# A change to a kernel

A Trainium2 kernel in raw Bass. Each change is traced through the code before it is run; then its result is given, and at the end why.

## The inputs

From the reference program:

~~~python
D_MODEL = 1024
BATCH = 1
SEQ = 128
DEPTH = 2
DEC_BATCH = 1
DEC_SEQ = 512
PAST_LEN = 128
GRID_W = 64
ROPE_BASE = 10000.0
NORM_EPS = 1e-6
NEG_INF = -1e30
QBLOCK = 128
N_BRANCH = 4
BRANCH_W = 256
RET_H = 4
RET_DK = 64
RET_DV = 64
RET_CHUNK = 128
WIN_HQ = 4
WIN_HKV = 2
WIN_HD = 64
WINDOW = 128
WIN_BLOCK = 128
DIFF_H = 4
DIFF_D = 32
DIFF_DV = 2 * DIFF_D
MLA_H = 4
MLA_NOPE = 64
MLA_ROPE = 32
MLA_V = 64
MLA_QRANK = 256
MLA_KVRANK = 128
D_FF = 2816
CONV_W = 3
IN_SPLITS = (RET_H * RET_DK, RET_H * RET_DK, RET_H * RET_DV, RET_H * RET_DV, WIN_HQ * WIN_HD, WIN_HKV * WIN_HD, WIN_HKV * WIN_HD, DIFF_H * 2 * DIFF_D, DIFF_H * 2 * DIFF_D, DIFF_H * DIFF_DV, MLA_QRANK, MLA_KVRANK, MLA_ROPE)
IN_WIDTH = sum(IN_SPLITS)
kernel_name = 'hybrid_diffusion_step'
~~~

The reference program's inputs, by name, type and shape:

~~~text
x_prompt: float32 [1, 128, 1024]
x_sample: float32 [1, 512, 1024]
state_ret: float32 [1, 2, 2, 4, 64, 64]
cache_win_k: float32 [1, 2, 128, 2, 64]
cache_win_v: float32 [1, 2, 128, 2, 64]
cache_diff_k: float32 [1, 2, 128, 4, 64]
cache_diff_v: float32 [1, 2, 128, 4, 64]
cache_mla_ckv: float32 [1, 2, 128, 128]
cache_mla_krope: float32 [1, 2, 128, 32]
c: float32 [1, 1024]
c_ctx: float32 [1024]
w_mod: float32 [2, 1024, 6144]
b_mod: float32 [2, 6144]
g_mix: float32 [2, 1024]
w_in: float32 [2, 1024, 2720]
ret_decay: float32 [2, 2, 4]
win_sink: float32 [2, 4]
diff_lambda: float32 [2, 4, 32]
g_diff: float32 [2, 64]
g_mla_q: float32 [2, 256]
w_mla_uq: float32 [2, 256, 384]
g_mla_kv: float32 [2, 128]
w_mla_ukv: float32 [2, 128, 512]
w_branch: float32 [2, 4, 256, 1024]
w_gate: float32 [2, 1024, 4096]
b_gate: float32 [2, 4096]
w_out: float32 [2, 1024, 1024]
g_ffn: float32 [2, 1024]
w_up: float32 [2, 1024, 5632]
b_up: float32 [2, 5632]
w_conv: float32 [2, 3, 5632]
b_conv: float32 [2, 5632]
w_down: float32 [2, 2816, 1024]
g_final: float32 [1024]
~~~

## The kernel

This version passes the check below. Parts that the changes do not touch are left out, as marked.

~~~python
import math
from contextlib import ExitStack
import numpy as np
import concourse.bass as bass
from concourse import mybir
F32 = mybir.dt.float32
F32R = mybir.dt.float32r
ACT = mybir.ActivationFunctionType
ALU = mybir.AluOpType
AX = mybir.AxisListType
P = 128
D = 1024
KD = D // P
DEPTH = 2
CTX = 128
LAT = 512
TOK = CTX + LAT
T = TOK // P
NL = LAT // P
HALF = TOK // 2
PAST = 128
KEYS = TOK + PAST
# ... lines 23 to 26 left out
FFT = D_FF // P
BW = 256
IN_W = 2720
NB = 4
SCALES = {1: 64 ** -0.5, 2: 32 ** -0.5, 3: 96 ** -0.5}
BANK = 512
PADDED = TOK + 2
# ... lines 34 to 39 left out
ACT_SLOTS = 10
# ... lines 41 to 55 left out
    at, where = 0, {}
    for name, n in CONST_COLS.items():
        where[name] = (at, n)
# ... lines 59 to 61 left out
    where, n = const_at()
# ... lines 63 to 88 left out
MOD_ORDER = [i for p in range(4) for i in (p, p + 4)] + list(range(8, 24))
PAIR_AT = {(g, dh, kh): 4 * g + 2 * dh + kh for g in range(2) for dh in range(2) for kh in range(2)}
def weight_units(li):
    mod = iter(MOD_ORDER[8 if li else 0:])
# ... lines 93 to 115 left out
PARTS = (slice(0, CUT), slice(CUT, TOK))
# ... lines 117 to 132 left out
HOME = unit_homes()
# ... lines 134 to 164 left out
N_MAPS, N_HEADS = len(MAPS), len(HEADS)
EARLY = 10
DIRECT_MOD = 14
def fill_order(br):
    n, at = br - 1, (8, 14, 18)[br - 1]
    gate = lambda c: ("gate", 16 * n + c)
    branch = lambda c: ("branch", 16 * n + c)
    mod, row = (lambda k: ("mod", at + k)), (lambda k: ("mod_row", at + k))
# ... lines 173 to 181 left out
    for k, where in enumerate((5, 13, 21, 29) if br == 2 else (5, 13, 21, 29, 35, 41)):
# ... lines 183 to 194 left out
FILL_BANK = {("gate", c): 7 for c in list(range(EARLY)) + [16]}
for br in (1, 2, 3):
    for q, item in enumerate(item for step in FILL[br] for item in step):
        FILL_BANK[item] = (7, 5)[(q + (br == 2)) % 2]
# ... lines 199 to 215 left out
def build(nc, a, outs):
    (y_prompt, y_sample, o_state, o_win_k, o_win_v, o_diff_k, o_diff_v, o_ckv, o_krope) = outs
    where, n_const = const_at()
    ctx = ExitStack()
    with ctx:
        slab = nc.alloc_sbuf_tensor("slab", [P, (nc.sbuf_usable_end - 1344) // 4], F32)
        top = [1536]
        def at(name, shape, dtype=F32, offset=None):
            size = int(np.prod(shape[1:])) * 4
            if offset is None:
                offset = top[0]
                top[0] += (size + 31) // 32 * 32
            assert offset + size <= nc.sbuf_usable_end - 64, (name, offset + size)
            return nc.alloc_sbuf_tensor_at(name, shape, dtype, offset=offset)
# ... lines 230 to 236 left out
        CONST = top[0]
# ... lines 238 to 243 left out
        mod = at("mod", [P, 48, 2])
# ... lines 245 to 258 left out
        g_mq = at("g_mq", [P, BW])
        g_mkv = at("g_mkv", [P, P])
        st5 = at("st5", [P, 4, 20])
# ... lines 262 to 268 stand in the diff
        z5 = at("z5", [P, T, 160], offset=FM + 12288)
        sq_q = at("sq_q", [P, T, BW], offset=FM + 15488)
        z_mq = at("z_mq", [P, T, 384], offset=Z1)
        v_mla = at("v_mla", [P, T + 1, BW], offset=Z0 + T * 160 * 4)
        rope_tmp = {1: at("rope1", [P, NL, 384], offset=TMP), 2: at("rope2", [P, NL, 512], offset=PR),
                    3: at("rope3", [P, NL, 4, 32], offset=TMP), 4: at("rope4", [P, NL, 1, 32], offset=FM + 20608)}
        dprod = at("dprod", [P, 2, 32], offset=TMP + 4096)
        decay_f = at("decay_f", [P, 4, P], offset=TMP)
        decay_b = at("decay_b", [P, 4, P], offset=TMP + 2048)
        probs = at("probs", [P, 4, TOK], offset=PR)
        probs_x = at("probs_x", [P, 2, TOK], offset=FM + 15488)
        probs_t = at("probs_t", [P, 2, T, P], offset=PTR)
        probs_u = {br: at(f"probs_u{br}", [P, 2, T, P], offset=o) for br, o in ((1, FM + 11264), (2, Z0), (3, Z1))}
        o_sq = at("o_sq", [P, 2, TOK], offset=Z0 + 5120)
        o_rms = at("o_rms", [P, 2, TOK], offset=PTR)
# ... lines 284 to 286 left out
        ret_g = at("ret_g", [P, 2, TOK], offset=PTR)
        sq_kv = at("sq_kv", [P, T, P], offset=PTR)
        rqk = at("rqk", [P, 4, TOK], offset=FM)
        dmask = at("dmask", [P, 4, P], offset=FM + 10240)
        qdec = at("qdec", [P, 4, P], offset=FM + 12288)
        kd = at("kd", [P, 2, 8, 64], offset=FM + 14336)
        states = at("states", [P, 2, NL, 2, 64], offset=FM + 18432)
# ... lines 294 to 296 left out
        wq_t, wk_t = at("wq_t", [P, 2, TOK], offset=FM), at("wk_t", [P, 2, KEYS], offset=FM + 5120)
        dq_t, dk_t = at("dq_t", [P, 2, TOK], offset=FM), at("dk_t", [P, 2, KEYS], offset=FM + 5120)
        mq_t, mk_t = at("mq_t", [P, 4, TOK], offset=FM), at("mk_t", [P, 4, KEYS], offset=FM + 10240)
        cq_t, ckv_t = at("cq_t", [P, 2, TOK], offset=PR), at("ckv_t", [P, KEYS], offset=PR + 5120)
# ... lines 301 to 309 stand in the diff
        sig = at("sig", [P, 2, TOK], offset=BASE + 57344)
        w_hi.append(at("w_hi_up", [P, 2048], F32R, offset=BASE + 40960))
        w_lo.append(at("w_lo_up", [P, 2048], F32R, offset=BASE + 49152))
        raw += [at(f"raw_early{i}", [P, 2048], offset=BASE + o) for i, o in enumerate((40960, 49152, 0, 8192))]
        o3_hi, o3_lo = at("o3_hi", [P, 2, TOK], F32R, offset=OTR), at("o3_lo", [P, 2, TOK], F32R, offset=OR)
        w3_hi, w3_lo = at("w3_hi", [P, 2, D], F32R, offset=BASE + 49152), at("w3_lo", [P, 2, D], F32R, offset=OTR + 5120)
        w2_hi = [at(f"w2_hi{i}", [P, 2, 256], F32R, offset=o) for i, o in
                 enumerate((CONST + 4 * where["mprev"][0], CONST + 4 * where["mprev"][0] + 2048, CONST + 4 * where["c16"][0], Z0))]
# ... lines 318 to 323 stand in the diff
        xn0 = at("xn0", [P, T, D], offset=BASE + 20480)
        xn = at("xn", [P, 2, D], offset=BASE + 57344)
        hn = at("hn", [P, 2, D], offset=BASE + 65536)
# ... lines 327 to 336 stand in the diff
        usig = at("usig", [P, PADDED], offset=FB + 15456)
        act = at("act", [P, PADDED], offset=FB + 18048)
        y_tm = at("y_tm", [P, T, D], offset=BASE + 57344)
        g_fin = at("g_fin", [P, D], offset=H_HI)
        crow = at("crow", [16, P], offset=BASE + 16384)
        def c(name, lo=0, hi=None):
            s, n = where[name]
            return const[:, s + lo:s + (n if hi is None else hi)]
        ident = c("ident")
        ps = ctx.enter_context(nc.psum_tensor("ps", [P, 8 * BANK], F32))
        def state_of(r, n):
            return state0[:, r] if n == (0, NL - 1)[r] else states[:, r, n]
        def bank(b, lo=0, hi=BANK):
            return ps[:, b * BANK + lo:b * BANK + hi]
        def mod_col(i):
            return FILL_BANK[("mod", i)] * BANK
# ... lines 353 to 360 left out
        def row_cols(t):
            return slice(t * P, t * P + P)
# ... lines 363 to 366 left out
        BMOD, GMIX, GFFN, BGATE, BUP, BCONV, GDIFF, WCONV = 0, 48, 56, 64, 96, 140, 184, (185, 229, 273)
        class Signal:
            def __init__(self, name, per_layer=1):
                self.sem, self.per = ctx.enter_context(nc.semaphore(name)), per_layer
# ... lines 371 to 387 left out
        branch_loaded = Signal("branch_loaded", 16 * NB)
        x_stored, x_loaded = Signal("x_stored", 16), Signal("x_loaded", 16 * T)
        g_mm, g_out = Signal("gate_chunk_product", 48), Signal("gate_chunk_ready", 48)
        b_mm, b_read, acc_sum = Signal("branch_chunk_product", 48), Signal("branch_chunk_gated", 48), Signal("gated_sum", 32)
# ... lines 392 to 409 left out
        pv_mm, oev_done = Signal("pv_product", N_HEADS // 2), Signal("heads_out", 3 * T)
        prep_in, prep_act, prep_done = Signal("mla_sums", 2), Signal("mla_by_scalar", 4), Signal("mla_normed")
        MLA_ITEMS = 4 + 1 + T + 2 + 4 + (T + 1) + 4
        mla_mm, mla_done = Signal("mla_product", MLA_ITEMS), Signal("mla_ready", MLA_ITEMS)
        gate_mm, br_mm, gate_sig, gate_read = (Signal(n, 8) for n in ("gate_product", "branch_product", "gate_tanh", "gate_read"))
# ... lines 415 to 420 stand in the diff
        grow_t, grow_c, rows_saved, grow_in = Signal("gate_rows_turned"), Signal("gate_rows_copied"), Signal("gate_rows_saved", 16), Signal("gate_rows_loaded", 64)
        pads_done = Signal("pads_zeroed")
        up_mm, up_done = Signal("up_product", FFT), Signal("up_ready", FFT)
        cv_done, sg_done, af_done = Signal("conv_ready", FFT), Signal("mlp_sigmoid", FFT), Signal("mlp_product", FFT)
        ah_done, al_done = Signal("act_high", FFT), Signal("act_ready", FFT)
# ... lines 426 to 430 left out
        vstep, vstart = Signal("vector_step"), Signal("vector_start")
        def counts(li):
            def now(sig, k):
                assert k > 0
                return li * sig.per + k
# ... lines 436 to 442 left out
        def query(br, t, h, m):
            cols = slice(t * P, t * P + P)
# ... lines 445 to 484 left out
        TAIL = 6 * BANK + 256
# ... lines 486 to 650 left out
        def _(pe):
# ... lines 652 to 660 left out
            for li in range(DEPTH):
# ... lines 662 to 673 left out
                def product3(outs2, w_hl, w_at, x_hl, x_at, first, final):
                    for q, (wi, xi) in enumerate(((0, 0), (0, 1), (1, 0))):
                        for out, at_ in zip(outs2, x_at):
                            ins = mm(out, w_at(w_hl[wi]), at_(x_hl[xi]), start=first and q == 0, stop=final and q == 2)
                    return ins
# ... lines 679 to 740 left out
                def first_product(turns):
                    n = G_COLS[0][1]
                    w_hl = [None, None]
# ... lines 744 to 760 left out
                def in_product(g, between=None, behind=()):
                    n, base = G_COLS[g][1], Z_BASE[g]
                    for half in range(2):
                        if (g, half) == (0, 0):
                            pe.wait_ge(lo_vec.sem, 1)
                            w_hl = [w[part_slot(li, 0)][:].rearrange("p (k n) -> p k n", k=4) for w in (w_hi, w_lo)]
                        else:
                            w_hl = split_unit("in", (g, half))
# ... lines 769 to 816 left out
                def gate_chunk(q, ks=range(KD)):
                    n, m, half = chunk_at(q)
                    w_hl = split_unit("gate", (n, m // 2))
                    cols = slice(half * HALF, half * HALF + HALF)
                    for k in ks:
                        last = product3([bank(FILL_BANK[("gate", q)], 0, HALF)], w_hl, lambda w: w[:, k, m % 2 * P:(m % 2 + 1) * P], (h_hi[:, k, cols], h_lo[:, k, cols]),
                                        [lambda ap: ap], k == 0, k == KD - 1)
                    if KD - 1 in ks:
                        last.then_inc(g_mm.sem, 1)
# ... lines 826 to 846 stand in the diff
                        sig, count = left_bank(other)
                        pe.wait_ge(sig.sem, now(sig, count))
                    mod_form = mod_direct if item[0] == "mod" and item[1] >= DIRECT_MOD else mod_unit
                    {"gate": gate_chunk, "branch": branch_chunk, "mod": mod_form, "mod_row": mod_transpose}[item[0]](item[1], **part)
                def attention(br, ahead=None):
                    head0 = 4 * T * (br - 1)
                    for i in range(STEPS):
                        for a_ in range(0 if i == 0 else i + 2, min(i + 3, 4 * T), 2) if br == 1 and i % 2 == 0 else ():
# ... lines 855 to 858 left out
                            for col, k0, n in runs:
                                for odd in range(2):
                                    last = mm(bank(score_bank(a_ + odd), col, col + n), query(br, t, h + odd, 0), keys(br, h + odd, 0, k0, n),
# ... lines 862 to 890 left out
                        if LAG + 1 <= i <= 4 * T + LAG and (i - LAG) % 2 == 0:
# ... lines 892 to 894 left out
                            if h == 0 and a_:
                                pe.wait_ge(oev_done.sem, now(oev_done, T * (br - 1) + t))
# ... lines 897 to 904 left out
                        if LAG <= i < 4 * T + LAG:
# ... lines 906 to 914 left out
                            for j in range(nb):
                                at_ = ps[:, TAIL:TAIL + P] if j == 4 else bank(pt_bank(br, a_), j * P, j * P + P)
# ... lines 917 to 965 left out
                for i in range(T + 1):
# ... lines 967 to 985 left out
                    if i:
# ... lines 987 to 992 left out
                        at_ = lambda j, odd: ps[64 * odd:64 * odd + 64, (4 + t % 2) * BANK + j * P:(4 + t % 2) * BANK + (j + 1) * P]
# ... lines 994 to 1107 left out
                def gate_tile(m):
                    w_hl = split_unit("gate", (3, m // 2))
# ... lines 1110 to 1141 left out
                def out_sweep(dh, kh, tiles):
                    w_hl = split_unit("out", (dh, kh))
# ... lines 1144 to 1166 left out
                def up_tile(j):
                    w_hl = split_unit("up", j)
# ... lines 1169 to 1183 left out
                def first_up(j, tokens):
                    w_hl = split_unit("up", j)
                    cols = PARTS[tokens]
# ... lines 1187 to 1201 left out
                def down_sweep(g, dh, kh, tiles, ks=None):
# ... lines 1203 to 1205 left out
                    w_hl = split_unit("down", (g, dh, kh))
                    ups = min(FFT, j0 + nj + AHEAD)
                    for t in tiles:
# ... lines 1209 to 1212 left out
                            pe.wait_ge(down_read.sem, now(down_read, 2 * T * g + t + 1))
                        if kh == 0 and dh == 1 and t >= 3 and (g, 0, 1) in PAIR_AT and li + 1 < DEPTH:
# ... lines 1215 to 1221 stand in the diff
                                pe.wait_ge(al_done.sem, now(al_done, j0 + k + 1))
                            sl = (j0 + k) % ACT_SLOTS
                            for q, (xi, wi) in enumerate(((0, 0), (0, 1), (1, 0))):
                                last = mm(bank(b), (a_hi, a_lo)[xi][:, sl, at_], w_hl[wi][:, k4, :],
# ... lines 1226 to 1228 left out
                        elif kh == 0 and t == T - 1:
# ... lines 1230 to 1232 left out
                def turn_mod_vectors():
                    pe.wait_ge(rows_in.sem, counts(li + 1)(rows_in, 16 * N_ROWS))
                    tr(bank(7, 0, 64), rows[0:64, 0, :], ident[0:64, 0:64]).then_inc(mvec_t.sem, 1)
# ... lines 1236 to 1259 left out
        def _(sc):
# ... lines 1261 to 1271 left out
            for li in range(DEPTH):
# ... lines 1273 to 1275 left out
                def round_unit():
# ... lines 1277 to 1287 left out
                    act_(w_hi[part_slot(li, s)][:, 0:n], raw[HOME[u]][:, 0:n], ACT.Copy).then_inc(hi_done.sem, 1)
                def round_quarter(q):
# ... lines 1290 to 1297 left out
                    ins = act_(w_hi[part_slot(li, s)][:, q * n:(q + 1) * n], raw[HOME[u]][:, q * n:(q + 1) * n], ACT.Copy)
# ... lines 1299 to 1325 left out
                def row_modulated(which, t):
# ... lines 1327 to 1330 left out
                    for k in range(KD // 2):
                        src = bank(TURN_BANK[which][t][k // 4], k % 4 * P, k % 4 * P + P)
                        ins = act_(hn[:, t % 2, k * P:(k + 1) * P], src, ACT.Identity, scale=scl[:, i, k, w:w + 1], bias=mod[:, 24 * i + k, w:w + 1])
# ... lines 1334 to 1403 left out
                def take_gate(q):
                    n, m, half = chunk_at(q)
# ... lines 1406 to 1411 left out
                def attention(br):
                    head0 = 4 * T * (br - 1)
                    for i in range(STEPS):
# ... lines 1415 to 1430 left out
                        if LAG <= i < 4 * T + LAG:
# ... lines 1432 to 1442 left out
                            ins = act_(turned(a_).rearrange("p b q -> p (b q)")[:, 0:min(nk, BANK)], bank(pt_bank(br, a_), 0, min(nk, BANK)), ACT.Copy)
                            if nk > BANK:
                                ins = act_(turned(a_)[:, 4, :], ps[:, TAIL:TAIL + P], ACT.Copy)
# ... lines 1446 to 1498 left out
                for t in range(T):
# ... lines 1500 to 1505 left out
                    act_(o_t[0][:, :, t * P:(t + 1) * P], src, ACT.Copy).then_inc(ro_done.sem, 1)
                round_unit()
                sc.wait_ge(branch_loaded.sem, now(branch_loaded, 16))
                act_(w0_hi[:].rearrange("p k n -> p (k n)"), w_br[:].rearrange("p k n -> p (k n)"), ACT.Copy).then_inc(w0_high.sem, 1)
# ... lines 1510 to 1517 left out
                for r in range(3):
                    sc.wait_ge(qk_mm.sem, now(qk_mm, r + 1))
                    if r == 2:
                        for half_ in range(2):
                            for g in range(2):
                                ins = act_(wk_t[64 * half_:64 * half_ + 64, g, :], ps[64 * g:64 * g + 64, 2 * BANK:2 * BANK + KEYS], ACT.Copy)
                        ins.then_inc(qk_done.sem, 1)
                    else:
                        act_(wq_t[:, r, :], bank((4, 0)[r], 0, TOK), ACT.Copy).then_inc(qk_done.sem, 1)
                take_gate(9)
# ... lines 1528 to 1533 stand in the diff
                sc.wait_ge(z_done.sem, now(z_done, 4 * T))
                store(o_diff_k[0, one].rearrange("l p h d -> p (l h d)"), z[0][:, 0, 256:512])
# ... lines 1536 to 1549 left out
                for r in range(4):
                    sc.wait_ge(qk_mm.sem, now(qk_mm, 3 + r + 1))
                    if r >= 2:
                        act_(dk_t[:, r - 2, :], bank((2, 4)[r - 2], 0, KEYS), ACT.Copy).then_inc(qk_done.sem, 1)
                    else:
                        act_(dq_t[:, r, :], bank((4, 0)[r], 0, TOK), ACT.Copy).then_inc(qk_done.sem, 1)
# ... lines 1556 to 1563 left out
                def take(dst, rows_, n, src=None):
# ... lines 1565 to 1567 left out
                    act_(dst, ps[0:rows_, b * BANK:b * BANK + n] if src is None else src(b), ACT.Copy).then_inc(mla_done.sem, 1)
# ... lines 1569 to 1595 left out
                def mix_high(m):
                    sc.wait_ge(mix_acc.sem, now(mix_acc, m + 1))
                    act_(mix_hi[:, m, :], acc[:, m, :], ACT.Copy, scale=0.5).then_inc(mix_h.sem, 1)
                def load_x(t):
                    sc.wait_ge(mix_done.sem, now(mix_done, -(-(t + 1) * D // TOK)))
# ... lines 1601 to 1610 left out
                sc.wait_ge(oev_done.sem, now(oev_done, 3 * T))
                act_(o3_hi[:].rearrange("p k n -> p (k n)"), o_t[1][:].rearrange("p k n -> p (k n)"), ACT.Copy).then_inc(o3_high.sem, 1)
                gate_tanh(0)
                sc.wait_ge(branch_loaded.sem, now(branch_loaded, 16 * NB))
                act_(w3_hi[:].rearrange("p k n -> p (k n)"), w_br[:].rearrange("p k n -> p (k n)"), ACT.Copy).then_inc(w3_high.sem, 1)
                sc.wait_ge(grow_t.sem, now(grow_t, 1))
                act_(gate_row[0:KD, :], ps[0:KD, 7 * BANK:8 * BANK], ACT.Copy).then_inc(grow_c.sem, 1)
# ... lines 1618 to 1641 left out
                for kind, j in MLP:
                    if kind == "up":
# ... lines 1644 to 1647 left out
                        for part in range(2):
                            bias = vcol[:, BUP + FFT * part + j:BUP + FFT * part + j + 1]
                            u = u_pad[:, j % 2, part, :]
                            edge, b0, b1 = (CUT, s4 + part, s4 + part + 2) if j < 2 else (HALF, s4 + 2 * part, s4 + 2 * part + 1)
                            for d0, b, c0, n in ((1, b0, 0, CTX), (2 + CTX, b0, CTX, edge - CTX), (2 + edge, b1, 0, TOK - edge)):
                                ins = act_(u[:, d0:d0 + n], bank(b, c0, c0 + n), ACT.Identity, bias=bias)
                        ins.then_inc(up_done.sem, 1)
                    if nxt[0] < N_SPLIT and (kind, j) != ("up", 0):
                        round_unit()
                    if kind == "up":
                        sc.wait_ge(cv_done.sem, now(cv_done, j + 1))
                        if j:
                            sc.wait_ge(af_done.sem, now(af_done, j))
                        act_(usig[:], conv[:, 1, :], ACT.Sigmoid).then_inc(sg_done.sem, 1)
                        sc.wait_ge(af_done.sem, now(af_done, j + 1))
# ... lines 1663 to 1669 stand in the diff
            for t in range(T - 1):
                row_rms("end", t, y_tm[:, t, :])
                if t == 0:
# ... lines 1673 to 1681 left out
        def _(ve):
            V = nc.vector
            tt, ts, stt = V.tensor_tensor, V.tensor_scalar, V.scalar_tensor_tensor
            V.memset(ones[:], 1.0).then_inc(made.sem, 1)
            V.memset(eps_c[:], EPS).then_inc(made.sem, 1)
            V.memset(lam_init[:], LAM0).then_inc(made.sem, 1)
            V.memset(cond_c[:], 0.0).then_inc(made.sem, 1)
            ve.wait_ge(made.sem, 4)
            ve.wait_ge(cond_t.sem, 1)
            V.tensor_copy(cond[:], bank(7, 0, 16)).then_inc(cond_raw.sem, 1)
# ... lines 1692 to 1696 left out
            V.tensor_copy(cond_c[:, :, 2:4], cond_k).then_inc(cond_done.sem, 1)
            step = Steps()
            def take_vectors(li):
                ve.wait_ge(vec_t.sem, counts(li)(vec_t, 1))
                V.tensor_copy(vcol[:], bank(7 if li else 6, 0, 317)).then_inc(vec_done.sem, 1)
# ... lines 1702 to 1704 left out
            def row_rstd(n, t):
                ve.wait_ge(rms_done.sem, n)
                V.reciprocal(st5[:, 1, t:t + 1], st5[:, 0, t:t + 1]).then_inc(rstd_done.sem, 1)
            for li in range(DEPTH):
                now = counts(li)
                def take_mod(i):
                    ve.wait_ge(mod_t.sem, now(mod_t, i - 7))
                    c0 = mod_t_col(i)
                    tt(mod[:, 2 * i:2 * i + 2, :], ps[:, c0:c0 + 4].rearrange("p (m w) -> p m w", m=2),
# ... lines 1714 to 1722 stand in the diff
                    ve.wait_ge(mod_mm.sem, counts(li + 1)(mod_mm, n + 1))
                    c0, i, half = ahead_col(n), MOD_ORDER[n], slice(2 * (n % 2), 2 * (n % 2) + 2)
                    V.transpose(mod_turned[:, half, :].rearrange("p b r -> p (b r)"), ps[:, c0:c0 + 64]).then_inc(vstep.sem, 1)
                    ve.wait_ge(vstep.sem, step())
                    sig, count = ahead_read(li + 1, n)
                    tt(mod[:, 2 * i:2 * i + 2, :], mod_turned[:, half, 0:2],
# ... lines 1729 to 1733 left out
                def take_pair(p):
# ... lines 1735 to 1737 left out
                    V.transpose(mod_turned[:].rearrange("p b r -> p (b r)"), ps[:, c0:c0 + P]).then_inc(vstep.sem, 1)
                    ve.wait_ge(vstep.sem, step())
                    for second in range(2):
                        i = p + 4 * second
                        ins = tt(mod[:, 2 * i:2 * i + 2, :], mod_turned[:, 2 * second:2 * second + 2, 0:2],
                                 mcol[:, 2 * i:2 * i + 2].unsqueeze(2).to_broadcast([P, 2, 2]), ALU.add)
                    ins.then_inc(mod_done.sem, 1)
# ... lines 1745 to 1750 left out
                def channel_modulated(k):
                    ve.wait_ge(turn_mm.sem, k + 1)
                    for w, c0, c1 in WHOLE:
                        ins = ts(t1[:, k % 2, c0:c1], bank(5, c0, c1), scl[:, 0, k, w:w + 1], mod[:, k, w:w + 1], ALU.mult, ALU.add)
                    ins.then_inc(t1_done.sem, 1)
                def channel_low(k):
                    ve.wait_ge(hh_done.sem, k + 1)
                    tt(h_lo[:, k, :], t1[:, k % 2, :], h_hi[:, k, :].bitcast(F32), ALU.subtract).then_inc(h_done.sem, 1)
                def row_modulated(layer, which, t):
# ... lines 1760 to 1763 left out
                    for k in range(KD // 2, KD):
                        src = bank(TURN_BANK[which][t][k // 4], k % 4 * P, k % 4 * P + P)
                        ins = ts(hn[:, t % 2, k * P:(k + 1) * P], src, scl[:, i, k, w:w + 1], mod[:, 24 * i + k, w:w + 1], ALU.mult, ALU.add)
                    ins.then_inc(t1_done.sem, 1)
# ... lines 1768 to 1841 left out
                def rope(zv, n, w, cos, sin, tmp, ready):
                    cosv = cos.rearrange("p (t c) -> p t c", t=NL)
                    sinv = sin.rearrange("p (t c) -> p t c", t=NL)
                    for t in range(NL):
                        ready(t + 1)
                        for i in range(4):
                            lo, other = i * w, (i ^ 1) * w
                            ins = tt(tmp[:, t, :, lo:lo + w], zv[:, t, :, other:other + w],
# ... lines 1850 to 1854 left out
                        ins = tt(zv[:, t], zv[:, t], tmp[:, t], ALU.add)
                    return ins
                def take_branch(q):
                    n, m, half = chunk_at(q)
# ... lines 1859 to 1862 left out
                        stt(to, to, 1.0, bank(FILL_BANK[("branch", q)], 0, HALF), ALU.add, ALU.mult).then_inc(b_read.sem, 1)
                    else:
                        part = gprod[:, half * HALF:(half + 1) * HALF]
                        stt(part, gs[:, q % 4, :], 1.0, bank(FILL_BANK[("branch", q)], 0, HALF), ALU.add, ALU.mult).then_inc(b_read.sem, 1)
# ... lines 1867 to 1984 left out
                def centre(ap, n):
# ... lines 1986 to 1989 left out
                    tt(ap, ap, st5[:, 1, 0:n].unsqueeze(2).to_broadcast([P, n, 64]), ALU.subtract).then_inc(vc_done.sem, 1)
# ... lines 1991 to 2010 left out
                V.tensor_copy(state_c[:].rearrange("p c d -> p (c d)"), bank(4, 0, 256)).then_inc(st_out.sem, 1)
                for r in range(2):
                    for n in (range(1, NL) if r == 0 else range(NL - 2, -1, -1)):
                        before, t = (n - 1, n) if r == 0 else (n + 1, n + 2)
                        for j in range(2):
                            ins = stt(states[:, r, n, j, :], state_of(r, before)[:, j, :], cdec[:, 2 * r + j:2 * r + j + 1],
                                      u_at(t, r)[:, j, :], ALU.mult, ALU.add)
                        if r == 1 and n == 0:
                            ins.then_inc(s_done.sem, 1)
                        else:
                            ins.then_inc(vstep.sem, 1)
# ... lines 2022 to 2035 left out
                def widen(rec):
                    V.reciprocal(st5[:, 3, :], st5[:, 2, :]).then_inc(vstep.sem, 1)
                    ve.wait_ge(vstep.sem, step())
                    return V.tensor_copy(rec[:].rearrange("p a j d -> p (a j) d"), st5[:, 3, :].unsqueeze(2).to_broadcast([P, 4 * T, 64]))
                flat = lambda ap: ap.rearrange("p k n -> p (k n)")
                ve.wait_ge(w0_high.sem, now(w0_high, 1))
                tt(flat(w3_lo[:]), flat(w_br[:]), flat(w0_hi[:]).bitcast(F32), ALU.subtract).then_inc(w0_done.sem, 1)
                ve.wait_ge(rv_act.sem, now(rv_act, 1))
                widen(ret_rec).then_inc(rx_done.sem, 1)
                for c2 in range(2):
                    ve.wait_ge(rx_mm.sem, now(rx_mm, c2 + 1))
                    tt(ret_g[:, c2, :], ret_g[:, c2, :], bank(5, 0, TOK), ALU.mult).then_inc(rx_read.sem, 1)
                    ve.wait_ge(rx_read.sem, now(rx_read, c2 + 1))
                    stt(o_t[0][:, c2, :], o_t[0][:, c2, :], 0.5, ret_g[:, c2, :], ALU.mult, ALU.mult).then_inc(ret_o.sem, 1)
                rope(z[0][:, 1:T, 0:384].rearrange("p t (n c) -> p t n c", c=64), 6, 16, c("c16"), c("s16"),
                     rope_tmp[1][:].rearrange("p t (n c) -> p t n c", c=64),
                     lambda t: ve.wait_ge(z_done.sem, now(z_done, 2 * T + t + 1))).then_inc(rope_done.sem, 1)
                ve.wait_ge(ret_o.sem, now(ret_o, 2))
                V.tensor_copy(flat(o0_hi[:]), flat(o_t[0][:])).then_inc(o0_high.sem, 1)
# ... lines 2055 to 2060 stand in the diff
                ve.wait_ge(prep_act.sem, now(prep_act, 1))
                V.tensor_reduce(st5[:, 0, 0:T], sq_q[:], AX.X, ALU.add).then_inc(prep_in.sem, 1)
                low_weights(("gate", (1, 0)), 1024, 2048, li)
                ve.wait_ge(prep_act.sem, now(prep_act, 2))
                V.reciprocal(st5[:, 0, 0:T], st5[:, 1, 0:T]).then_inc(vstep.sem, 1)
# ... lines 2066 to 2071 left out
                V.tensor_reduce(st5[:, 0, T:2 * T], sq_kv[:], AX.X, ALU.add).then_inc(prep_in.sem, 1)
# ... lines 2073 to 2075 left out
                V.reciprocal(st5[:, 0, T:2 * T], st5[:, 1, T:2 * T]).then_inc(vstep.sem, 1)
# ... lines 2077 to 2081 left out
                ve.wait_ge(branch_loaded.sem, now(branch_loaded, 48))
                for i in range(4):
                    ins = V.tensor_copy(w2_hi[i][:], w_br[:, :, 256 * i:256 * i + 256])
                ins.then_inc(w2_high.sem, 1)
# ... lines 2086 to 2090 left out
                for c2 in range(2):
                    ve.wait_ge(mla_done.sem, now(mla_done, 5 + T + c2 + 1))
                    stt(o_t[0][:, c2, :], o_t[0][:, c2, :], vcol[:, GDIFF:GDIFF + 1], o_rms[:, c2, :], ALU.mult, ALU.mult).then_inc(diff_o.sem, 1)
                ve.wait_ge(w2_high.sem, now(w2_high, 1))
                for i in range(4):
                    cols = slice(256 * i, 256 * i + 256)
                    ins = tt(w3_lo[:, :, cols], w_br[:, :, cols], w2_hi[i][:].bitcast(F32), ALU.subtract)
                ins.then_inc(w2_done.sem, 1)
                ve.wait_ge(mla_mm.sem, now(mla_mm, MLA_ITEMS))
                ve.wait_ge(diff_o.sem, now(diff_o, 2))
                V.tensor_copy(o2_hi[:].rearrange("p k n -> p (k n)"), o_t[0][:].rearrange("p k n -> p (k n)")).then_inc(o2_high.sem, 1)
                ve.wait_ge(o2_high.sem, now(o2_high, 1))
                tt(o2_lo[:].rearrange("p k n -> p (k n)"), o_t[0][:].rearrange("p k n -> p (k n)"), o2_hi[:].rearrange("p k n -> p (k n)").bitcast(F32), ALU.subtract)\
                    .then_inc(o2_done.sem, 1)
# ... lines 2105 to 2114 left out
                for m in range(KD):
# ... lines 2116 to 2121 left out
                    stt(mix_lo[:, m, :], acc[:, m, :], 0.5, mix_hi[:, m, :].bitcast(F32), ALU.mult, ALU.subtract).then_inc(mix_done.sem, 1)
                ve.wait_ge(x_loaded.sem, now(x_loaded, 16 * T))
                ve.wait_ge(grow_in.sem, now(grow_in, 32))
                def add_rows(t, dh, parts, gated, done, n):
                    cols = slice(dh * BANK, dh * BANK + BANK)
                    tt(parts[:, n % 2, :], bank(ROW_BANK[dh][t]), grow[:, min(t, 1), cols], ALU.mult).then_inc(gated.sem, 1)
                    ve.wait_ge(gated.sem, now(gated, n))
                    tt(x[:, t, cols], x[:, t, cols], parts[:, n % 2, :], ALU.add).then_inc(done.sem, 1)
# ... lines 2130 to 2138 left out
                for col, n in ((0, 1), (1 + CTX, 1), (UB - 2, 2)):
                    ins = V.memset(u_pad[:, :, :, col:col + n], 0.0)
                ins.then_inc(pads_done.sem, 1)
                def conv_tile(j):
                    ve.wait_ge(up_done.sem, now(up_done, j + 1))
                    for part in range(2):
                        col = lambda b0: vcol[:, b0 + FFT * part + j:b0 + FFT * part + j + 1]
                        u, cv = u_pad[:, j % 2, part, :], conv[:, part, :]
                        ts(cv, u[:, 0:PADDED], col(WCONV[0]), col(BCONV), ALU.mult, ALU.add).then_inc(vstep.sem, 1)
                        ve.wait_ge(vstep.sem, step())
                        stt(cv, u[:, 1:1 + PADDED], col(WCONV[1]), cv, ALU.mult, ALU.add).then_inc(vstep.sem, 1)
                        ve.wait_ge(vstep.sem, step())
                        ins = stt(cv, u[:, 2:2 + PADDED], col(WCONV[2]), cv, ALU.mult, ALU.add)
                        if part == 0:
                            ins.then_inc(vstep.sem, 1)
                            ve.wait_ge(vstep.sem, step())
                    ins.then_inc(cv_done.sem, 1)
                    ve.wait_ge(cv_done.sem, now(cv_done, j + 1))
                    ve.wait_ge(sg_done.sem, now(sg_done, j + 1))
                    tt(act[:], conv[:, 1, :], usig[:], ALU.mult).then_inc(vstep.sem, 1)
# ... lines 2159 to 2165 stand in the diff
                    add_rows(t, dh, part_down, down_read, x_down, n)
                def take_mod_vectors():
                    ve.wait_ge(mvec_t.sem, 1)
                    V.tensor_copy(mcol[:], bank(7, 0, 64)).then_inc(mvec_done.sem, 1)
# ... lines 2170 to 2187 left out
            def y_rows(t):
                ve.wait_ge(rstd_done.sem, ROW_BASE[li, "end"] + t + 1)
                for half in range(2 if t == T - 1 else 0):
                    cols = slice(half * BANK, half * BANK + BANK)
                    stt(y_tm[:, t, cols], x[:, t, cols], st5[:, 1, t:t + 1], g_fin[:, cols], ALU.mult, ALU.mult).then_inc(y_done.sem, 1)
# ... lines 2193 to 2230 left out
~~~

## The check

Each version is built for the chip and then run in the instruction-level simulator with its race detector on. The run must end, and the outputs must be finite and agree with the reference within bounds. A version can fail by a data race, a semaphore race, a deadlock, NaN or inf, wrong values, a read of memory that it has not written, or a refusal by the build. The simulator fills memory that was never written with NaN and refuses most reads of bytes that still belong to an earlier tile.

## Change 1, to the kernel above

~~~diff
--- before.py
+++ after.py
@@ -262,7 +262,7 @@
         stat = at("stat", [P, 7, 8])
         eps_c = at("eps_c", [P, 1])
         token = at("token", [P, 1])
-        BASE = (top[0] + 31) // 32 * 32
+        BASE = (top[0] + 511) // 512 * 512
         Z0, Z1, TMP, PR, PTR, OR, FM, OTR = (BASE + b for b in (0, 10240, 20480, 26624, 36864, 41984, 47104, 69632))
         NT = BASE + 53760
         z = [at("z0", [P, T, 512], offset=Z0), at("z1", [P, T, 512], offset=Z1)]
@@ -301,9 +301,9 @@
         o_t = [at("o_t0", [P, 2, TOK], offset=OTR), at("o_t1", [P, 2, TOK], offset=OR)]
         w_br = at("w_br", [P, 2, D], offset=OTR + 5120)
         gprod = at("gprod", [P, TOK], offset=OTR + 13312)
-        rows = at("rows", [P, 4, P], offset=OTR + 17920)
-        dlam = at("dlam", [P, 4, 32], offset=OTR + 19968)
-        mod_row = at("mod_row", [P, 2, 256], offset=OTR + 17920)
+        rows = at("rows", [P, 4, P], offset=OTR + 17824)
+        dlam = at("dlam", [P, 4, 32], offset=BASE + 86176)
+        mod_row = at("mod_row", [P, 2, 256], offset=OTR + 17824)
         gs = at("gs", [P, 4, HALF], offset=TMP)
         mix_hi = at("mix_hi", [P, KD, TOK], F32R, offset=BASE)
         mix_lo = at("mix_lo", [P, KD, TOK], F32R, offset=BASE + 20480)
@@ -318,6 +318,10 @@
         o2_hi, o2_lo = at("o2_hi", [P, 2, TOK], F32R, offset=Z1 + 5120), at("o2_lo", [P, 2, TOK], F32R, offset=OTR)
         w0_hi = at("w0_hi", [P, 2, D], F32R, offset=Z1)
         o0_hi, o0_lo = at("o0_hi", [P, 2, TOK], F32R, offset=FM + 16384), at("o0_lo", [P, 2, TOK], F32R, offset=OTR)
+        o1_hi, o1_lo = at("o1_hi", [P, 2, TOK], F32R, offset=CONST + 4 * where["mprev"][0]), at("o1_lo", [P, 2, TOK], F32R, offset=OR)
+        w1_hi = [at("w1_hi", [P, 2, 512], F32R, offset=OTR + 15872)]
+        w1_hi += [at(f"w1_hi{m}", [P, 2, P], F32R, offset=o) for m, o in
+                  ((4, TMP + 5120), (5, FM + 11264), (6, FM + 21120), (7, CONST + 4 * where["s16"][0]))]
         x_saved = nc.dram_tensor("x_saved", [P, T, D], F32).ap()
         gate_rows = nc.dram_tensor("gate_rows", [DEPTH, 2, 2, D], F32).ap()
         t1 = at("t1", [P, 2, TOK], offset=NT + 5120)
@@ -327,10 +331,10 @@
         part_out = at("part_out", [P, 2, BANK], offset=BASE + 73728)
         part_down = at("part_down", [P, 2, BANK], offset=BASE + 51392)
         grow = at("grow", [P, 2, D], offset=BASE + 77984)
-        mod_turned = at("mod_turned", [P, 4, 32], offset=BASE + 86208)
+        mod_turned = at("mod_turned", [P, 4, 32], offset=OTR + 19872)
         gate_row = at("gate_row", [P, BANK], offset=BASE + 85504)
-        a_hi = at("a_hi", [P, ACT_SLOTS, PADDED], F32R, offset=BASE)
-        a_lo = at("a_lo", [P, ACT_SLOTS, PADDED], F32R, offset=BASE + 25696)
+        a_hi = at("a_hi", [P, ACT_SLOTS, TOK], F32R, offset=BASE)
+        a_lo = at("a_lo", [P, ACT_SLOTS, TOK], F32R, offset=BASE + 25600)
         FB = BASE + 57344
         u_pad = at("u_pad", [P, 2, 2, UB], offset=FB)
         conv = at("conv", [P, 2, PADDED], offset=FB + 10304)
@@ -415,6 +419,7 @@
         o3_high, o3_done, w3_high, w3_done = (Signal(n) for n in ("last_heads_high", "last_heads_ready", "last_branch_high", "last_branch_ready"))
         w2_high, w2_done, o2_high, o2_done = (Signal(n) for n in ("third_branch_high", "third_branch_ready", "third_heads_high", "third_heads_ready"))
         w0_high, w0_done, o0_high, o0_done = (Signal(n) for n in ("first_branch_high", "first_branch_ready", "first_heads_high", "first_heads_ready"))
+        w1_high, w1_done, o1_high, o1_done = (Signal(n) for n in ("second_branch_high", "second_branch_ready", "second_heads_high", "second_heads_ready"))
         tables_back = Signal("tables_loaded_again")
         mix_acc, mix_h, mix_done = Signal("mixed_sum", 8), Signal("mixed_high", 8), Signal("mixed_ready", 8)
         out_mm, out_half, out_read, x_out = Signal("out_product", 2 * T), Signal("out_first_half", 2), Signal("out_gated", 2 * T), Signal("x_after_mixers", 2 * T)
@@ -826,21 +831,19 @@
                 def branch_chunk(q):
                     n, m, half = chunk_at(q)
                     cols = slice(half * HALF, (half + 1) * HALF)
-                    if n != 1:
-                        for done in ((w0_done, o0_done), None, (w2_done, o2_done))[n]:
-                            pe.wait_ge(done.sem, now(done, 1))
-                        high = (w0_hi[:, :, m * P:(m + 1) * P], None, w2_hi[m // 2][:, :, m % 2 * P:(m % 2 + 1) * P])[n]
-                        w_hl = [high, w3_lo[:, :, m * P:(m + 1) * P]]
-                        o_hl = ((o0_hi, o0_lo), None, (o2_hi, o2_lo))[n]
-                        for k in range(2):
-                            last = product3([bank(FILL_BANK[("branch", q)], 0, HALF)], w_hl, lambda w: w[:, k], [o[:, k, cols] for o in o_hl],
-                                            [lambda ap: ap], k == 0, k == 1)
-                        last.then_inc(b_mm.sem, 1)
-                        return
-                    pe.wait_ge(branch_loaded.sem, now(branch_loaded, 16 * (n + 1)))
+                    for done in ((w0_done, o0_done), (w1_done, o1_done), (w2_done, o2_done))[n]:
+                        pe.wait_ge(done.sem, now(done, 1))
+                    if n == 0:
+                        high = w0_hi[:, :, m * P:(m + 1) * P]
+                    elif n == 1:
+                        high = w1_hi[0][:, :, m * P:(m + 1) * P] if m < 4 else w1_hi[m - 3][:]
+                    else:
+                        high = w2_hi[m // 2][:, :, m % 2 * P:(m % 2 + 1) * P]
+                    w_hl = [high, w3_lo[:, :, m * P:(m + 1) * P]]
+                    o_hl = ((o0_hi, o0_lo), (o1_hi, o1_lo), (o2_hi, o2_lo))[n]
                     for k in range(2):
-                        last = mm(bank(FILL_BANK[("branch", q)], 0, HALF), w_br[:, k, m * P:(m + 1) * P], o_t[n % 2][:, k, half * HALF:(half + 1) * HALF],
-                                  start=k == 0, stop=k == 1)
+                        last = product3([bank(FILL_BANK[("branch", q)], 0, HALF)], w_hl, lambda w: w[:, k], [o[:, k, cols] for o in o_hl],
+                                        [lambda ap: ap], k == 0, k == 1)
                     last.then_inc(b_mm.sem, 1)
                 def fill(item, **part):
                     for other in ahead_on_bank(item):
@@ -1215,7 +1218,7 @@
                             sig, count = ahead_read(li + 1, PAIR_AT[g, 0, 1])
                             pe.wait_ge(sig.sem, count)
                             pe.wait_ge(mvec_done.sem, counts(li + 1)(mvec_done, 1))
-                        at_ = slice(t * P + (t > 0), t * P + (t > 0) + P)
+                        at_ = row_cols(t)
                         for k4 in ks:
                             k = kh * nk + k4
                             if dh == 0 and t == 0:
@@ -1528,6 +1531,8 @@
                 sc.wait_ge(cache_out.sem, now(cache_out, 16 * 6))
                 attention(1)
                 load_branch(1)
+                sc.wait_ge(oev_done.sem, now(oev_done, T))
+                act_(o1_hi[:].rearrange("p k n -> p (k n)"), o_t[1][:].rearrange("p k n -> p (k n)"), ACT.Copy).then_inc(o1_high.sem, 1)
                 round_unit()
                 take_z(3)
                 round_unit()
@@ -1663,7 +1668,8 @@
                         if j >= ACT_SLOTS:
                             before = next(g_ for g_, (a0, n_) in enumerate(UP_GROUPS) if a0 <= j - ACT_SLOTS < a0 + n_)
                             sc.wait_ge(down_mm.sem, now(down_mm, 2 * T * (before + 1)))
-                        act_(a_hi[:, j % ACT_SLOTS, :], act[:], ACT.Copy).then_inc(ah_done.sem, 1)
+                        act_(a_hi[:, j % ACT_SLOTS, 0:CTX], act[:, 0:CTX], ACT.Copy)
+                        act_(a_hi[:, j % ACT_SLOTS, CTX:TOK], act[:, 1 + CTX:1 + TOK], ACT.Copy).then_inc(ah_done.sem, 1)
                 assert nxt[0] == N_SPLIT
                 root_table()
                 sc.wait_ge(cache_out.sem, now(cache_out, 16 * 10))
@@ -1714,9 +1720,9 @@
                        vcol[:, BMOD + 2 * i:BMOD + 2 * i + 2].unsqueeze(2).to_broadcast([P, 2, 2]), ALU.add).then_inc(mod_done.sem, 1)
                 def take_direct(i):
                     ve.wait_ge(mod_mm.sem, now(mod_mm, i + 1))
-                    V.transpose(mod_turned[:, 0:2, :].rearrange("p b r -> p (b r)"), ps[:, mod_col(i):mod_col(i) + 64]).then_inc(vstep.sem, 1)
+                    V.transpose(mod_turned[:, 2:4, :].rearrange("p b r -> p (b r)"), ps[:, mod_col(i):mod_col(i) + 64]).then_inc(vstep.sem, 1)
                     ve.wait_ge(vstep.sem, step())
-                    tt(mod[:, 2 * i:2 * i + 2, :], mod_turned[:, 0:2, 0:2],
+                    tt(mod[:, 2 * i:2 * i + 2, :], mod_turned[:, 2:4, 0:2],
                        vcol[:, BMOD + 2 * i:BMOD + 2 * i + 2].unsqueeze(2).to_broadcast([P, 2, 2]), ALU.add).then_inc(mod_done.sem, 1)
                 def take_ahead(n):
                     ve.wait_ge(mvec_done.sem, li + 2)
@@ -2055,6 +2061,17 @@
                 ve.wait_ge(o0_high.sem, now(o0_high, 1))
                 tt(flat(o0_lo[:]), flat(o_t[0][:]), flat(o0_hi[:]).bitcast(F32), ALU.subtract).then_inc(o0_done.sem, 1)
                 attention(1)
+                ve.wait_ge(o1_high.sem, now(o1_high, 1))
+                tt(flat(o1_lo[:]), flat(o_t[1][:]), flat(o1_hi[:]).bitcast(F32), ALU.subtract).then_inc(o1_done.sem, 1)
+                ve.wait_ge(branch_loaded.sem, now(branch_loaded, 32))
+                pieces = [(w1_hi[0], slice(0, 512))] + [(w1_hi[m - 3], slice(m * P, (m + 1) * P)) for m in range(4, KD)]
+                for high, cols in pieces:
+                    ins = V.tensor_copy(high[:], w_br[:, :, cols])
+                ins.then_inc(w1_high.sem, 1)
+                ve.wait_ge(w1_high.sem, now(w1_high, 1))
+                for high, cols in pieces:
+                    ins = tt(w3_lo[:, :, cols], w_br[:, :, cols], high[:].bitcast(F32), ALU.subtract)
+                ins.then_inc(w1_done.sem, 1)
                 rope(z[0][:, 1:T, :].rearrange("p t (n c) -> p t n c", c=32), 16, 8, c("c8"), c("s8"),
                      rope_tmp[2][:].rearrange("p t (n c) -> p t n c", c=32),
                      lambda t: ve.wait_ge(z_done.sem, now(z_done, 3 * T + t + 1))).then_inc(rope_done.sem, 1)
@@ -2159,7 +2176,9 @@
                     ve.wait_ge(vstep.sem, step())
                     tt(act[:], act[:], conv[:, 0, :], ALU.mult).then_inc(af_done.sem, 1)
                     ve.wait_ge(ah_done.sem, now(ah_done, j + 1))
-                    tt(a_lo[:, j % ACT_SLOTS, :], act[:], a_hi[:, j % ACT_SLOTS, :].bitcast(F32), ALU.subtract).then_inc(al_done.sem, 1)
+                    sl = j % ACT_SLOTS
+                    tt(a_lo[:, sl, 0:CTX], act[:, 0:CTX], a_hi[:, sl, 0:CTX].bitcast(F32), ALU.subtract)
+                    tt(a_lo[:, sl, CTX:TOK], act[:, 1 + CTX:1 + TOK], a_hi[:, sl, CTX:TOK].bitcast(F32), ALU.subtract).then_inc(al_done.sem, 1)
                 def take_down(g, dh, t):
                     n = 2 * T * g + T * dh + t + 1
                     ve.wait_ge(down_mm.sem, now(down_mm, n))
~~~

### Trace

1. The diff, hunk by hunk.
 - `BASE` is rounded to 512 instead of 32.
 - `rows` and `mod_row` move to OTR+17824, and `dlam` to BASE+86176.
 - New tiles are `o1_hi` (at mprev), `o1_lo` (OR) and five `w1_hi` pieces.
 - `mod_turned` moves to OTR+19872. `a_hi` and `a_lo` lose their two pad columns.
 - Four signals are added. `branch_chunk` uses the split product for n=1 as well.
 - The down product reads `row_cols(t)`.
 - ACT gains the `o1_hi` copy and writes `a_hi` in two pieces.
 - `take_direct` uses blocks 2:4.
 - VectorE gains `o1_lo`, the `w1_hi` copies and `w3_lo` for branch 1, and writes `a_lo` in two pieces.

2. Bytes at the top, relative to BASE, with OTR = 69632.
 - `w_br` is 74752..82944 and `gprod` 82944..85504.
 - `w1_hi[0]` is 2*512*4 = 4096 bytes, 85504..89600.
 - `rows` and `mod_row` are 87456..89504. `mod_turned` is 89504..90016.
 - `dlam` is 86176..86688 and `grow` 77984..86176. `gate_row` is 85504..87552.
 - The old top was 90112 and the new one is 90016, 96 bytes lower. The rounding can raise BASE by up to 480, and `top[0]` depends on left-out lines. The sum cannot be formed.

3. Does `take_direct` during attention(2) write into the live `w1_hi[0]`? The overlap is 89504..89600, the first 24 floats of block 0. `V.transpose(mod_turned[:, 2:4, :]...` starts at 89504+256 = 89760, clear of it. `take_ahead` uses both halves, but its inputs are the next layer's products, taken alongside the down sweeps. `take_pair` is tied to the opening mod chunks of a layer. The new block choice closes this place.

4. Does `mod_row` meet `w1_hi[0]`? `at` is 8, 14, 18 for branches 1 to 3. Items of 14 and over go to `mod_direct`, so only 8..13 pass through `mod_row`, in FILL[1]. The first `w1_hi` write stands after VectorE's `attention(1)`. `take_mod` waits `mod_t`, which PE raises on the transpose reading `mod_row`. The exact place of the last take is left out, but FILL[1] belongs to attention(1).

5. `gate_row` overlaps `rows` in 87456..87552 and all of `dlam`, on partitions 0..7. Could a load for the next layer precede ACT's `act_(gate_row[0:KD, :]...`? The load lines and their waits are left out. Its reader `turn_mod_vectors` belongs to the down phase, after `gate_row` was saved. `dlam` starts exactly where `grow` ends, which fits a load made while `grow` is live. No printed line shows a fault.

6. `dlam` and `w1_hi[0]`: the lambda product uses `dprod` at TMP+4096..4352, which `gs` (TMP..TMP+5120) and `rope1` also cover. Its printed buffers point to a use ahead of those. The reading line is left out.

7. The other pieces.
 - m=4 is TMP+5120..6144. `gs` ends at 5120 and PR begins at 6144. `rope1` covered it, on VectorE and earlier.
 - m=5 is FM+11264..12288. `dk_t` ends at 11264 and `z5` begins at 12288. `probs_u[1]` held it, and PE's reads precede the heads output counted by `oev_done`.
 - m=6 is FM+21120..22144. `rope4` ends at 21120. `o0_hi` covers FM+16384..21504, so 384 bytes overlap. Its readers on PE are the n=0 chunks. VectorE's `take_branch` consumes them in attention(1), and `branch_loaded` 32 needs `w_br` (also `w3_lo`) free of them.
 - m=7 is at s16, 1024 bytes. With NL=4 and 64 columns the table is 1024 bytes. Its printed reader is the window rope, before attention(1). `w2_hi[2]` already spans c16 plus 2048 bytes, so `tables_back` has to restore it.
 - `mk_t` (FM+10240..22528) covers m=5 and m=6. It follows attention(2), because `mq_t` overlies `dq_t` and `cq_t` overlies `probs`. The n=1 chunks are FILL[2], earlier on PE, and matmuls complete in program order.

8. `o1_hi` spans 5120 bytes from mprev, while `w2_hi[0]` and `w2_hi[1]` cover 4096. Is the last 1024 a table still needed, such as c8, or one not reloaded? CONST_COLS and the reload are left out. This is the riskiest unseen point. The later write of `w2_hi` over `o1_hi` waits `branch_loaded` 48, a load over `w3_lo` that must follow the n=1 products.

9. Waits for branch 1, first layer, T=5.
 - ACT passes attention(1) and `load_branch(1)`, then waits `oev_done` 5, the count of window output tiles. It copies `o_t[1]` and raises `o1_high` to 1.
 - VectorE waits for it, then writes `o1_lo` at OR in place over `o_t[1]`. Each element is read at the address it is written to, after ACT's read. `o1_done` = 1.
 - It waits `branch_loaded` 32 and copies five pieces. `w1_high` sits on the last, and the wait on it covers the read-back. The Trainium skill calls VectorE strict FIFO and wants a semaphore for read-after-write, and that is present.
 - The `w3_lo` pieces subtract in place over `w_br`. `w1_done` = 1.
 - Is there a cycle? PE needs `w1_done` only in FILL[2]. ACT needs `oev_done` 5 from the finished attention(1) and nothing from the new VectorE block. No cycle.
 - In the second layer `now` adds 1 per signal, matching one increment each.

10. Indices in `branch_chunk`: m=0..3 takes `w1_hi[0][:, :, m*P:(m+1)*P]`, ending at 512. m=4 takes `w1_hi[1]` and m=7 `w1_hi[4]`, five entries in all. `pieces` uses m-3 likewise. `w[:, k]` is [128,128] and the moving part 320 columns, inside one bank. All operands are F32R and the `bitcast(F32)` reads follow the form of branches 0 and 2. The removed `branch_loaded` wait on PE is covered through `w1_done`.

11. The pad removal. `u_pad` puts token 0 at 1 and token 128 at 130, and conv output p is centred on p+1. Context is p=0..127 and the rest p=129..640. `act[:, 1 + CTX:1 + TOK]` is 129..640, 512 columns into 128..639. The down product at t=1 reads 128..255 and at t=4 512..639. `a_hi` takes 25600 bytes, `a_lo` ends at 51200, and `part_down` starts at 51392. Both pieces run on one FIFO engine with the increment on the second, so slot reuse and `ah_done` hold.

12. Weighing up. No printed line gives a race, a deadlock or a wrong index. The riskiest new access is `o1_hi` over the const tables. The finished `attention(1)` ahead of the copy closes it against the mask readers, while the reach of its last 1024 bytes stays unseen. Next come the early life of `rows` and `dlam`, then space. The byte choices 21120 and 5120 start exactly where `rope4` and `gs` end, and blocks 2:4 lie clear of `w1_hi[0]`. The forecast is a pass. If it fails, wrong values or a race from a hidden overlap is likeliest.

Verdict before the run: it passes the check (chance of passing: 77 in 100).

### Result

The version passed the check. It also gave the right result on a Trainium2 chip.

## Why change 1 passed

A near version read memory that it had not written, or went out of bounds:

~~~text
RuntimeError: Attempt to read data for sbuf tensor grow_171 (id: 129) accessed memory that's potentially conflicting with
  - mod_turned_172 (line 229, 
~~~

From that version to this one (the hunks that bear on the fault; 4 others are left out):

~~~diff
--- before.py
+++ after.py
@@ -302,7 +302,7 @@
         w_br = at("w_br", [P, 2, D], offset=OTR + 5120)
         gprod = at("gprod", [P, TOK], offset=OTR + 13312)
-        rows = at("rows", [P, 4, P], offset=OTR + 17920)
-        dlam = at("dlam", [P, 4, 32], offset=OTR + 19968)
-        mod_row = at("mod_row", [P, 2, 256], offset=OTR + 17920)
+        rows = at("rows", [P, 4, P], offset=OTR + 17824)
+        dlam = at("dlam", [P, 4, 32], offset=BASE + 86176)
+        mod_row = at("mod_row", [P, 2, 256], offset=OTR + 17824)
         gs = at("gs", [P, 4, HALF], offset=TMP)
         mix_hi = at("mix_hi", [P, KD, TOK], F32R, offset=BASE)
@@ -320,5 +320,5 @@
         o0_hi, o0_lo = at("o0_hi", [P, 2, TOK], F32R, offset=FM + 16384), at("o0_lo", [P, 2, TOK], F32R, offset=OTR)
         o1_hi, o1_lo = at("o1_hi", [P, 2, TOK], F32R, offset=CONST + 4 * where["mprev"][0]), at("o1_lo", [P, 2, TOK], F32R, offset=OR)
-        w1_hi = [at("w1_hi", [P, 2, 512], F32R, offset=OTR + 16128)]
+        w1_hi = [at("w1_hi", [P, 2, 512], F32R, offset=OTR + 15872)]
         w1_hi += [at(f"w1_hi{m}", [P, 2, P], F32R, offset=o) for m, o in
                   ((4, TMP + 5120), (5, FM + 11264), (6, FM + 21120), (7, CONST + 4 * where["s16"][0]))]
@@ -332,8 +332,8 @@
         part_down = at("part_down", [P, 2, BANK], offset=BASE + 51392)
         grow = at("grow", [P, 2, D], offset=BASE + 77984)
-        mod_turned = at("mod_turned", [P, 4, 32], offset=BASE + 85504)
+        mod_turned = at("mod_turned", [P, 4, 32], offset=OTR + 19872)
         gate_row = at("gate_row", [P, BANK], offset=BASE + 85504)
-        a_hi = at("a_hi", [P, ACT_SLOTS, PADDED], F32R, offset=BASE)
-        a_lo = at("a_lo", [P, ACT_SLOTS, PADDED], F32R, offset=BASE + 25696)
+        a_hi = at("a_hi", [P, ACT_SLOTS, TOK], F32R, offset=BASE)
+        a_lo = at("a_lo", [P, ACT_SLOTS, TOK], F32R, offset=BASE + 25600)
         FB = BASE + 57344
         u_pad = at("u_pad", [P, 2, 2, UB], offset=FB)
@@ -1720,7 +1721,7 @@
                 def take_direct(i):
                     ve.wait_ge(mod_mm.sem, now(mod_mm, i + 1))
-                    V.transpose(mod_turned[:, 0:2, :].rearrange("p b r -> p (b r)"), ps[:, mod_col(i):mod_col(i) + 64]).then_inc(vstep.sem, 1)
+                    V.transpose(mod_turned[:, 2:4, :].rearrange("p b r -> p (b r)"), ps[:, mod_col(i):mod_col(i) + 64]).then_inc(vstep.sem, 1)
                     ve.wait_ge(vstep.sem, step())
-                    tt(mod[:, 2 * i:2 * i + 2, :], mod_turned[:, 0:2, 0:2],
+                    tt(mod[:, 2 * i:2 * i + 2, :], mod_turned[:, 2:4, 0:2],
                        vcol[:, BMOD + 2 * i:BMOD + 2 * i + 2].unsqueeze(2).to_broadcast([P, 2, 2]), ALU.add).then_inc(mod_done.sem, 1)
                 def take_ahead(n):
~~~

The place most easily broken is `mod_turned`. The new `w1_hi[0]` takes 4096 bytes high in the slab, so the scratch tile has to move without touching `grow`, at BASE+77984..86176.

In the near version `mod_turned` stood at BASE+85504..86016, wholly inside `grow`. Those are columns 856..983 of `grow` row 1, which `add_rows` reads for `dh` 1 and `t` of 1 or more. The message names exactly this pair, `grow` and `mod_turned`. The writer is likely `take_ahead`, whose inputs are next-layer products made while `take_down` still reads `grow`; the calls are not printed.

Here `mod_turned = at("mod_turned", [P, 4, 32], offset=OTR + 19872)` is BASE+89504..90016, 3328 bytes past the end of `grow`. Room comes from `rows` and `mod_row`, now ending at 89504, and `dlam`, now at 86176, where `grow` ends. `w1_hi[0]` ends at 89600 and shares 96 bytes with block 0, so `take_direct` uses blocks 2:4, from 89760.

The deciding rule, from the message: the simulator refuses most reads of bytes that another tile has taken. The offsets come from the code. In the kernel before the change, offset BASE+86208 protected `mod_turned`, 32 bytes above `grow`.

The trace in hindsight. The forecast was right. Steps 2 and 3 decided it, but only in part: step 2 lists `mod_turned` at 89504..90016 and `grow` at 77984..86176, and step 3 clears `take_direct` from `w1_hi[0]`. No step asks whether `take_ahead` writes into a live `grow`, the pair that broke the near version, and step 12 ranks `o1_hi` as riskiest instead. Steps 4 to 8 rested partly on left-out lines: the place of the fills, the loads of `rows` and `dlam`, the lambda reader, the reload of the tables, and the last 1024 bytes of `o1_hi`. The pass settles these for the checked run, and shows that the space fits, which step 2 left open.

To carry over. When a scratch tile in a hand-placed slab is moved to make room for another, compare its new bytes with every tile live at each of its uses, the late ones such as `take_ahead` during the down sweeps included, and check which blocks each use touches.
